# A change to a kernel

A Trainium2 kernel in Tile. Each change is traced through the code before it is run; then its result is given, and at the end why.

## The inputs

From the reference program:

~~~python
D_MODEL = 2048
BATCH = 1
SEQ = 512
DEPTH = 1
DEC_BATCH = 8
DEC_SEQ = 1
PAST_LEN = 2048
PAGE_SIZE = 128
N_META = 16
HG_WIDTH = D_MODEL // 2
AT_WIDTH = D_MODEL - HG_WIDTH
HG_DK = 128
HG_DV = 128
HG_HEADS = HG_WIDTH // HG_DV
HG_KW = HG_HEADS * HG_DK
AT_DQK = 64
AT_DV = 2 * AT_DQK
AT_HEADS = AT_WIDTH // AT_DV
AT_QKW = AT_HEADS * 2 * AT_DQK
N_BUCKETS = 32
MAX_DISTANCE = 128
MAX_EXACT = N_BUCKETS // 2
CHUNK = 64
Q_BLOCK = 128
RMS_EPS = 1e-6
NEG_INF = -1e30
PROJ_WIDTHS = [HG_KW, HG_KW, HG_WIDTH, HG_WIDTH, AT_QKW, AT_QKW, AT_WIDTH, AT_WIDTH]
D_IN = sum(PROJ_WIDTHS)
SPLIT_OFFSETS = [int(v) for v in np.cumsum(PROJ_WIDTHS)[:-1]]
kernel_name = "hymba_hgrn2_diffattn_decode_step"
_drawn_inputs = setup_inputs
def setup_inputs(seed: int = 0) -> dict:
    key = jax.random.key(seed)
    ks = jax.random.split(key, 16)
    n_pages = PAST_LEN // PAGE_SIZE
    n_phys = (5 * DEC_BATCH * n_pages + 3) // 4
    perm = jax.random.permutation(ks[5], n_phys)[:DEC_BATCH * n_pages]
    page_table = perm.reshape(DEC_BATCH, n_pages).astype(jnp.int32)
    f32 = jnp.float32
    return {
        "x_prompt": jax.random.normal(ks[0], (BATCH, SEQ, D_MODEL), f32),
        "x_sample": jax.random.normal(ks[1], (DEC_BATCH, DEC_SEQ, D_MODEL), f32),
        "cache_k": jax.random.normal(ks[2], (DEPTH, n_phys, PAGE_SIZE, AT_HEADS, 2 * AT_DQK), f32),
        "cache_v": jax.random.normal(ks[3], (DEPTH, n_phys, PAGE_SIZE, AT_HEADS, AT_DV), f32),
        "state_hgrn": 0.3 * jax.random.normal(ks[4], (DEPTH, DEC_BATCH, HG_HEADS, HG_DK, HG_DV), f32),
        "page_table": page_table,
        "meta_tokens": jax.random.normal(ks[6], (N_META, D_MODEL), f32),
        "rel_bias": 0.1 * jax.random.normal(ks[7], (N_BUCKETS, AT_HEADS), f32),
        "hgrn_lb": 0.1 * jax.random.normal(ks[8], (DEPTH + 1, HG_KW), f32),
        "norm_g": 1.0 + 0.02 * jax.random.normal(ks[9], (DEPTH, D_MODEL), f32),
        "w_in": jax.random.normal(ks[10], (DEPTH, D_MODEL, D_IN), f32) * D_MODEL ** -0.5,
        "hgrn_norm_g": 1.0 + 0.02 * jax.random.normal(ks[11], (DEPTH, HG_DV), f32),
        "diff_norm_g": 1.0 + 0.02 * jax.random.normal(ks[12], (DEPTH, AT_DV), f32),
        "diff_lambda": 0.1 * jax.random.normal(ks[13], (DEPTH, 4, AT_DQK), f32),
        "w_out": jax.random.normal(ks[14], (DEPTH, D_MODEL, D_MODEL), f32) * D_MODEL ** -0.5,
        "final_norm_g": 1.0 + 0.02 * jax.random.normal(ks[15], (D_MODEL,), f32),
    }
def setup_inputs(seed=0):
    import zlib
    import numpy as np
    out = dict(_drawn_inputs(seed))
    spreads = {}
    factors = {'rel_bias': 2.863,
     'hgrn_norm_g': 6.319,
     'diff_norm_g': 8.0,
     'diff_lambda': 8.0,
     'final_norm_g': 2.722}
    for name, (base, spread) in spreads.items():
        noise = np.random.default_rng([zlib.crc32(name.encode()), seed]).standard_normal(out[name].shape)
        drawn = base * np.exp(spread * noise) if base else spread * noise
        out[name] = __import__('jax').numpy.asarray(drawn.astype(out[name].dtype))
    for name, factor in factors.items():
        out[name] = (out[name] * factor).astype(out[name].dtype)
    return out
~~~

## The kernel

This version passes the check below. Parts that the changes do not touch are left out, as marked.

~~~python
import math
from contextlib import ExitStack
import numpy as np
import concourse.bass as bass
import concourse.tile as tile
from concourse import mybir
from concourse._compat import with_exitstack
F32 = mybir.dt.float32
F32R = mybir.dt.float32r
U32 = mybir.dt.uint32
I32 = mybir.dt.int32
AF = mybir.ActivationFunctionType
ALU = mybir.AluOpType
AX = mybir.AxisListType
P = 128
D = 2048
KC = D // P
SEQ = 512
NS = 8
NM = 16
CK = NM + SEQ + NS
CQ = SEQ + NS
S0 = SEQ
K0 = NM + SEQ
NKEY = NM + SEQ
H = 8
NPG = 16
NPHYS = 160
CHUNK = 64
EPS = 1e-6
NEG = -1e30
LAM_INIT = 0.8 - 0.6 * math.exp(-0.3 * 0)
W = 656
def rel_bucket(n):
    n = np.maximum(n, 0)
    nl = np.maximum(n, 16).astype(np.float32)
    large = 16 + (np.log(nl / np.float32(16)) / np.float32(math.log(128 / 16)) * np.float32(16)).astype(np.int32)
    return np.where(n < 16, n, np.minimum(large, 31))
def shape_constants():
# ... lines 40 to 43 left out
    scan[:, 0] = 0.0
    scan[:, NM:K0:CHUNK] = 0.0
    scan[:, K0:] = 0.0
    cst = np.concatenate([ident, pair, scan], axis=1)
    x = np.arange(W)
    dist = 400 - np.where(x < 528, x, x - W)
    strip = np.where(dist >= 0, rel_bucket(dist), 32)
    far = np.full(P, rel_bucket(np.array(129)))
    near = rel_bucket(P - np.arange(P))
    new = np.zeros(P, np.int64)
    cols = np.concatenate([strip, far, near, new])
    oh = (np.arange(33)[:, None] == cols[None, :]).astype(np.float32)
    return cst, oh
OF = W
NOH = W + 3 * P
class Counted:
    def __init__(self, eng, clock, name):
        self.eng, self.clock, self.name = eng, clock, name
# ... lines 62 to 80 left out
def ap_dtype(ap):
    return ap.dtype
@with_exitstack
def layer_kernel(ctx: ExitStack, tc: tile.TileContext, A):
    nc = tc.nc
    PSUM = bass.MemoryType.PSUM
    cp = ctx.enter_context(tc.tile_pool(name="const", bufs=1))
    big = ctx.enter_context(tc.tile_pool(name="big", bufs=1))
    wp = ctx.enter_context(tc.tile_pool(name="wp", bufs=2))
    mp = ctx.enter_context(tc.tile_pool(name="mp", bufs=1))
    sm = ctx.enter_context(tc.tile_pool(name="sm", bufs=2))
    psd = ctx.enter_context(tc.tile_pool(name="psd", bufs=3, space=PSUM))
    pst = ctx.enter_context(tc.tile_pool(name="pst", bufs=2, space=PSUM))
    pss = ctx.enter_context(tc.tile_pool(name="pss", bufs=2, space=PSUM))
    psv = ctx.enter_context(tc.tile_pool(name="psv", bufs=1, space=PSUM))
    dr = ctx.enter_context(tc.tile_pool(name="dr", bufs=1, space=bass.MemoryType.DRAM))
    clock = {"pe": 0.0, "dve": 0.0, "act": 0.0, "dma": 0.0}
    V, G, T = Counted(nc.vector, clock, "dve"), nc.gpsimd, Counted(nc.tensor, clock, "pe")
    load, store = nc.sync.dma_start, nc.scalar.dma_start
    class Act(Counted):
        def __getattr__(self, op):
            return getattr(self.eng, op) if op == "preload_act_table_set" else Counted.__getattr__(self, op)
    S = Act(nc.scalar, clock, "act")
    EXPLN = "natural_log_exp_and_others"
    S.preload_act_table_set(EXPLN)
    def tp(name):
        return pst.tile([P, 512], F32, name=name, tag="tp")
    def sc(name):
        return pss.tile([P, 512], F32, name=name, tag="sc")
    pre = ctx.enter_context(ExitStack())
    hw = pre.enter_context(tc.tile_pool(name="pre", bufs=1))
    ident = cp.tile([P, P], F32, name="ident")
# ... lines 113 to 115 left out
    def load_x(j):
        xs[j] = hw.tile([P, D], F32, name=f"x{j}", tag=f"L{j % 4}")
        load(out=xs[j], in_=A["x_prompt"][0, j * P:(j + 1) * P, :])
    grow = hw.tile([1, D], F32, name="grow", tag="grow")
    store(out=grow, in_=A["norm_g"])
    rowg = hw.tile([KC, P], F32, name="rowg", tag="rowg")
    store(out=rowg, in_=A["norm_g"][0].rearrange("(k p) -> k p", p=P))
    xs4 = hw.tile([NM + NS, D], F32, name="x4", tag="L3")
# ... lines 124 to 128 left out
    ones = cp.tile([P, P], F32, name="ones")
    G.memset(ones, 1.0)
    eps = cp.tile([P, 1], F32, name="eps")
    G.memset(eps, EPS)
    gB = hw.tile([P, D], F32, name="gB", tag="gB")
    warm = psv.tile([P, 512], F32, name="warm", tag="pv")
    def keep_warm(n):
        for _ in range(n):
            T.matmul(warm[:, :P], ones, ones, start=True, stop=True)
    GK = 4
    NPB = 6
    NG = KC // GK
    RATE = 3.0
    LEAD = 3
    def win(o):
        return A["w_in"][0, :, o * P:(o + 1) * P]
    HQ, HF, HI, HG, AQ, AK, AV, AG = (8 * i for i in range(8))
    blocks = []
    MID = NM + SEQ // 2
    hq_, hk_ = ((NM, MID), (MID, CK)), ((0, MID), (MID, CK))
    for h in range(H):
        blocks.append((f"aq{h}", win(AQ + h), hq_))
    for h in range(H):
        blocks.append((f"ak{h}", win(AK + h), hk_))
    for h in range(H):
        blocks.append((f"av{h}", win(AV + h), hk_))
    for h in range(H):
        hi_, hf_ = (f"hi{h}", win(HI + h), hk_), (f"hf{h}", win(HF + h), hk_)
        blocks += [hf_, hi_] if h == 0 else [hi_, hf_]
        blocks.append((f"hq{h}", win(HQ + h), hq_))
    for h in range(H):
        blocks.append((f"hg{h}", win(HG + h), hq_))
    for h in range(H):
        blocks.append((f"ag{h}", win(AG + h), hq_))
    NIN = len(blocks)
    LASTP = ((0, 256), (256, 384), (384, CQ))
    for n in range(KC):
        blocks.append((f"o{n}", A["w_out"][0, :, n * P:(n + 1) * P], ((0, 256), (256, CQ)) if n < KC - 1 else LASTP))
    NB = len(blocks)
    raws, parts, psums = {}, {}, {}
    def arrival(mb):
        clock["dma"] = max(clock["dma"], clock["pe"], clock["dve"]) + mb * RATE
        return clock["dma"] + 2.0
    def load_raw(i):
        b, z = divmod(i, 2)
        if b < NB:
            raws[i] = wp.tile([P, KC // 2, P], F32, name="raw", tag="raw", bufs=3)
            arrival(0.5)
            (store if i > 2 else load)(out=raws[i], in_=blocks[b][1][z * D // 2:(z + 1) * D // 2, :].rearrange("(k p) n -> p k n", p=P))
    def split(u):
# ... lines 179 to 183 left out
        hi = wp.tile([P, GK, P], F32R, name="hi", tag="hi", bufs=4)
        lo = wp.tile([P, GK, P], F32R, name="lo", tag="lo", bufs=4)
        S.copy(hi, raw)
        (V if lo_on_dve(b, g) else G).tensor_tensor(lo, raw, hi.bitcast(F32), op=ALU.subtract)
        parts[u] = (hi, lo)
        if z == 0 and i:
            load_raw(i + 2)
    def lo_on_dve(b, g):
        return b == 1 or (0 < b < 8 and g % 2 == 0) or (b >= NIN and g == 1)
    def group(u, mh, ml, only=None):
# ... lines 194 to 196 left out
        if b not in psums:
            psums[b] = [psd.tile([P, c1 - c0], F32, name="ps", tag="ps") for c0, c1 in halves]
        hi, lo = parts[u] if keep else parts.pop(u)
        for z, ((c0, c1), ps) in enumerate(zip(halves, psums[b])):
            if only not in (None, z):
                continue
            for kk in range(GK):
                k = g * GK + kk
                T.matmul(ps, hi[:, kk, :], mh[g][:, kk, c0:c1], start=k == 0, stop=False)
                T.matmul(ps, hi[:, kk, :], ml[g][:, kk, c0:c1], start=False, stop=False)
            for kk in range(GK):
                k = g * GK + kk
                T.matmul(ps, lo[:, kk, :], mh[g][:, kk, c0:c1], start=False, stop=k == KC - 1)
    load_raw(0)
    xh = [big.tile([P, GK, CK], F32R, name=f"xh{g}", tag=f"xh{g}") for g in range(NG)]
    xl = [big.tile([P, GK, CK], F32R, name=f"xl{g}", tag=f"xl{g}") for g in range(NG)]
    junk = mp.tile([P, D], mybir.dt.bfloat16, name="junk", tag="aq")
    turn = [0]
    stats = {}
    def norm_stat(j):
        n = xn[j]
        ss = stats[j] = sm.tile([P, 1], F32, name="ss", bufs=5)
        S.activation(junk[:n], xs[j][:n], AF.Square, accum_out=ss[:n])
        S.activation(ss[:n], ss[:n], AF.Ln, scale=1.0 / D, bias=eps[:n])
        S.activation(ss[:n], ss[:n], AF.Exp, scale=-0.5)
    def norm_scale(j, q):
        cs = slice(q * 512, (q + 1) * 512)
        V.scalar_tensor_tensor(xs[j][:, cs], xs[j][:, cs], stats[j], gB[:, cs], op0=ALU.mult, op1=ALU.mult)
    def to_columns(j, g):
        turn[0] += 1
        t = (tp if turn[0] % 2 else sc)("t_x")
        for kk in range(GK):
            T.transpose(t[:, kk * P:(kk + 1) * P], xs[j][:, (g * GK + kk) * P:(g * GK + kk + 1) * P], ident)
        t3 = t.rearrange("p (k c) -> p k c", c=P)
        cs = slice(NM + j * P, NM + (j + 1) * P)
        S.copy(xh[g][:, :, cs], t3)
        V.tensor_tensor(xl[g][:, :, cs], t3, xh[g][:, :, cs].bitcast(F32), op=ALU.subtract)
    load_x(2)
    load_raw(1)
# ... lines 236 to 240 left out
    for q in range(4):
        t = (tp if q % 2 else sc)("t_g")
        T.matmul(t, ones[0:1, :], grow[:, q * 512:(q + 1) * 512], start=True, stop=True)
        gb.append(t)
    tg = psd.tile([P, 512], F32, name="t_gx", tag="ps")
    T.transpose(tg[:, 0:KC], rowg, ident[:KC, :KC])
    gx = hw.tile([P, KC], F32, name="gx", tag="gx")
# ... lines 248 to 250 left out
    t = psd.tile([P, 512], F32, name="t_xs", tag="ps")
# ... lines 252 to 260 left out
    x24 = hw.tile([P, KC, 24], F32, name="x24", tag="x24")
# ... lines 262 to 264 left out
    def small_columns(g):
        for c0, c1, s0, s1 in ((0, NM, 0, NM), (K0, CK, NM, NM + NS)):
            xv = x24[:, g * GK:(g + 1) * GK, s0:s1]
            G.tensor_copy(xh[g][:, :, c0:c1], xv)
            G.tensor_tensor(xl[g][:, :, c0:c1], xv, xh[g][:, :, c0:c1].bitcast(F32), op=ALU.subtract)
# ... lines 270 to 304 left out
    rows = hw.tile([18, P], F32, name="rows", tag="rows")
# ... lines 306 to 308 left out
    oh = hw.tile([33, NOH], F32, name="oh", tag="oh")
    store(out=oh, in_=A["oh"])
    relb = hw.tile([33, H], F32, name="relb", tag="relb")
    V.memset(relb[32:33, :], NEG)
    store(out=relb[0:32, :], in_=A["rel_bias"])
    dl = hw.tile([P, 256], F32, name="dl", tag="dl")
    store(out=dl, in_=A["diff_lambda"].rearrange("a b c -> a (b c)").to_broadcast([P, 256]))
    ptab = cp.tile([1, P], I32, name="ptab")
    store(out=ptab, in_=A["page_table"].rearrange("(o s) p -> o (s p)", o=1))
    cst = cp.tile([P, P + CK], F32, name="cst")
# ... lines 319 to 321 left out
    dp = hw.tile([P, 2, 64], F32, name="dp", tag="dp")
    dlv = dl.rearrange("p (a b c) -> p a b c", a=2, b=2)
    nlam = cp.tile([P, 1], F32, name="nlam")
    lb = cp.tile([P, H], F32, name="lb")
    lb1 = cp.tile([P, H], F32, name="lb1")
    bm = cp.tile([P, 3, H], F32, name="bm")
    bdec = cp.tile([P, NPG, 2 * H], F32, name="bdec")
    b_far, b_near, b_new = bm[:, 0, :], bm[:, 1, :], bm[:, 2, :]
    rowd = dr.tile([H, W], F32, name="rowd")
    skew = dr.tile([H, P * W], F32, name="skew")
    gat = cp.tile([P, 1], F32, name="gat")
    cols = cp.tile([P, 18], F32, name="cols")
    ghg = cols[:, 16:17]
    def small_constants():
        t = tp("t_rows")
        T.transpose(t[:, :18], rows, ident[:18, :18])
        V.tensor_copy(cols, t[:, :18])
        V.tensor_scalar(gat, cols[:, 17:18], 1.0 - LAM_INIT, None, op0=ALU.mult)
        V.tensor_tensor(dp, dlv[:, :, 0, :], dlv[:, :, 1, :], op=ALU.mult)
        dsum = sm.tile([P, 2], F32, name="dsum", bufs=1)
        V.tensor_reduce(dsum, dp, axis=AX.X, op=ALU.add)
        lbm = sm.tile([P, H], F32, name="lbm", bufs=1)
        lbe = sm.tile([P, 2, H], F32, name="lbe", bufs=1)
        lbr = cols[:, 0:16].rearrange("p (r h) -> p r h", r=2)
        V.tensor_tensor(lbm, lbr[:, 0, :], lbr[:, 1, :], op=ALU.max)
        V.tensor_tensor(lbe, lbr, lbm.unsqueeze(1).to_broadcast([P, 2, H]), op=ALU.subtract)
# ... lines 348 to 350 left out
        brow = hw.tile([H, W], F32, name="brow", tag="brow")
        for c0, c1 in ((0, 512), (512, W)):
            t = tp("t_br")
            T.matmul(t[:H, :c1 - c0], relb, oh[:, c0:c1], start=True, stop=True)
            V.tensor_scalar(brow[:, c0:c1], t[:H, :c1 - c0], -1.0, None, op0=ALU.mult)
        yield
# ... lines 357 to 360 left out
        V.tensor_tensor(lb, lbe[:, 0, :], lbm, op=ALU.mult)
        V.tensor_scalar(lb1, lb, -1.0, 1.0, op0=ALU.mult, op1=ALU.add)
        yield
        store(out=rowd, in_=brow)
        t = tp("t_bm")
        for i in range(3):
            T.matmul(t[:, i * H:(i + 1) * H], oh[:, OF + i * P:OF + (i + 1) * P], relb, start=True, stop=True)
        V.tensor_copy(bm.rearrange("p m h -> p (m h)"), t[:, :3 * H])
        for c in range(2):
            bv = bdec.rearrange("p g (h c) -> p g h c", c=2)[:, :, :, c]
            V.tensor_copy(bv[:, 0:NPG - 1, :], b_far.unsqueeze(1).to_broadcast([P, NPG - 1, H]))
            V.tensor_copy(bv[:, NPG - 1, :], b_near)
        for h in range(H):
            yield
            store(out=skew[h].rearrange("(p w) -> p w", w=W), in_=rowd[h:h + 1, :].to_broadcast([P, W]))
        flag("const")
    for g in range(NG):
        group(g, xh, xl, 1)
        split(NG + g)
    aq = mp.tile([P, H, CQ], F32, name="aq")
    ak = [None] * H
    hgm = [None] * H
    akS = cp.tile([P, NS, H], F32, name="akS")
    avS = cp.tile([P, NS, H], F32, name="avS")
    oSa = cp.tile([P, NS, H], F32, name="oSa")
    oSh = cp.tile([P, H, NS], F32, name="oSh")
    wnew = cp.tile([P, NS, H], F32, name="wnew")
    snew = cp.tile([P, NS, H, 2], F32, name="snew")
    gSh = cp.tile([P, H, NS], F32, name="gSh")
    gSa = cp.tile([P, H, NS], F32, name="gSa")
    amask = [cp.tile([P, P], F32, name=f"am{i}") for i in range(2)]
    for a in amask:
        G.memset(a, 0.0)
    slot = [0]
    flags = {}
    threads = []
    pages = []
    def flag(name):
        flags[name] = slot[0]
    def spawn(gen, *after, first=False):
        threads.insert(0 if first else len(threads), [gen, list(after), 0])
    def step_threads():
        ran = False
        for th in list(threads):
            if th[2] > slot[0] or any(flags.get(f, slot[0]) >= slot[0] for f in th[1]):
                continue
            ran = True
            try:
                w = next(th[0])
                th[2] = slot[0] + (w if isinstance(w, int) else 1)
                th[1] = [] if w is None or isinstance(w, int) else [w] if isinstance(w, str) else list(w)
            except StopIteration:
                threads.remove(th)
        return ran
    UNIT, BEHIND, SOON = 1.8, 2.4, 0.0
    def fill():
        while clock["dve"] + UNIT < clock["pe"] and (done[0] >= len(ready) or ready[done[0]] < clock["pe"] + SOON) and page_step():
            pass
        clock["dve"] = max(clock["dve"], clock["pe"] - BEHIND)
    def later(slots, **k):
        def gen():
            yield slots
            store(**k)
        spawn(gen())
    qd = dr.tile([NS, H * P], F32, name="qd")
    hvd = [dr.tile([NS, P], F32, name=f"hvd{h}") for h in range(H)]
# ... lines 427 to 429 left out
    AHEAD = NPB - 1
    KA = 3
# ... lines 432 to 441 left out
    def load_pages(upto):
        while len(loaded) < min(upto, len(steps)):
            kind, s, g = steps[len(loaded)]
            i = s * NPG + g
            t = pg.tile([P, H * P], F32, name="pgt", tag="pg", bufs=NPB)
            r = nc.sync.value_load(ptab[0:1, i:i + 1], min_val=0, max_val=NPHYS - 1)
            load(out=t, in_=(ck if kind == "k" else cv)[bass.ds(r, 1), :, :].rearrange("o t c -> (o t) c"))
            loaded.append(t)
            ready.append(arrival(0.5))
    half = [0]
    qready = {}
    def load_q(s):
        if s < NS:
            qbs[s] = pg.tile([P, H * P], F32, name="qb", tag="acc" if s == 1 else "qb")
            qready[s] = arrival(0.5)
            load(out=qbs[s], in_=qd[s:s + 1, :].to_broadcast([P, H * P]))
    def page_step():
# ... lines 459 to 461 left out
        kind, s, g = steps[i]
        z = half[0]
        if z == 0:
            if kind == "k" and (flags.get("q", slot[0]) >= slot[0] or g == 0 and s >= KA and f"w{s - KA}" not in flags):
# ... lines 466 to 469 left out
            if g == 0 and kind == "k":
                scs[s] = sm.tile([P, NPG + 1, 2 * H], F32, name="scd", bufs=KA)
            elif g == 0:
                accs[s] = pg.tile([P, H, P], F32, name="acc", tag="acc")
# ... lines 474 to 480 left out
        else:
            acc, w = accs[s], ws[s]
            vt = pt.rearrange("p (h d) -> p h d", d=P)
            for h in range(z * H // 2, (z + 1) * H // 2):
                if g == 0:
                    V.tensor_scalar(acc[:, h, :], vt[:, h, :], w[:, g, h:h + 1], None, op0=ALU.mult)
                else:
                    V.scalar_tensor_tensor(acc[:, h, :], vt[:, h, :], w[:, g, h:h + 1], acc[:, h, :], op0=ALU.mult, op1=ALU.add)
        half[0] = 1 - z
        if z:
            if g == NPG - 1:
# ... lines 492 to 498 left out
            load_pages(i + 1 + AHEAD)
        return True
    def softmax_dec(s):
        sco = scs[s]
        scp = sco[:, 0:NPG, :]
        V.tensor_tensor(scp, scp, bdec, op=ALU.add)
        V.tensor_copy(sco[:, NPG, :], snew[:, s].rearrange("p h c -> p (h c)"))
        mx = sm.tile([P, 2 * H], F32, name="mx", bufs=1)
        V.tensor_reduce(mx, sco.rearrange("p g a -> p a g"), axis=AX.X, op=ALU.max)
        yield 2
        t = tp("t_mx")
        T.transpose(t[:2 * H, :P], mx, ident)
        m16 = sm.tile([2 * H, 1], F32, name="m16", bufs=1)
        V.tensor_reduce(m16, t[:2 * H, :P], axis=AX.X, op=ALU.max)
        yield 2
        t2 = tp("t_mb")
        T.matmul(t2[:, :2 * H], m16.to_broadcast([2 * H, P]), ident[:2 * H, :2 * H], start=True, stop=True)
        V.tensor_tensor(sco, sco, t2[:, :2 * H].unsqueeze(1).to_broadcast([P, NPG + 1, 2 * H]), op=ALU.subtract)
        S.activation(sco, sco, AF.Exp)
        yield 2
        rs = sm.tile([P, 2 * H], F32, name="rs", bufs=1)
        V.tensor_reduce(rs, scp.rearrange("p g a -> p a g"), axis=AX.X, op=ALU.add)
        yield 2
        t3 = tp("t_sum")
        T.matmul(t3[:, :2 * H], ones, rs, start=True, stop=True)
        cf = sm.tile([P, 2 * H], F32, name="cf", bufs=1)
        V.tensor_tensor(cf, t3[:, :2 * H], sco[:, NPG, :], op=ALU.add)
        V.reciprocal(cf, cf)
        c1 = cf.rearrange("p (h c) -> p h c", c=2)[:, :, 1]
        V.tensor_scalar(c1, c1, nlam, None, op0=ALU.mult)
        V.tensor_tensor(sco, sco, cf.unsqueeze(1).to_broadcast([P, NPG + 1, 2 * H]), op=ALU.mult)
        w = sm.tile([P, NPG, H], F32, name="wd", bufs=KA)
# ... lines 531 to 535 left out
    def pv_end(s):
        yield
        t = tp("t_o")
        for h in range(H):
            T.matmul(t[:, h:h + 1], accs[s][:, h, :], ones[:, 0:1], start=True, stop=True)
        S.copy(oSa[:, s, :], t[:, 0:H])
        flag(f"pv{s}")
    def decode_q():
        for b in range(2):
            qs = hw.tile([NS, 512], F32, name="qs", tag="t3", bufs=2)
            t = tp("t_q")
            for h in range(4):
                T.transpose(t[:NS, h * P:(h + 1) * P], aq[:, b * 4 + h, S0:S0 + NS], ident)
            S.activation(qs, t[:NS, :], AF.Copy, scale=-1.0)
            store(out=qd[:, b * 512:(b + 1) * 512], in_=qs)
# ... lines 551 to 555 left out
    def decode_snew():
        pr = sm.tile([P, NS, H], F32, name="pr", bufs=1)
        V.tensor_tensor(pr, aq[:, :, S0:S0 + NS].rearrange("p h s -> p s h"), akS, op=ALU.mult)
        yield
        for c in range(2):
            cs = slice(c * 64, (c + 1) * 64)
            t = tp("t_sn")
            T.matmul(t[:, :NS * H], ones[cs, :], pr[cs].rearrange("p s h -> p (s h)"), start=True, stop=True)
            V.tensor_tensor(snew[:, :, :, c], b_new.unsqueeze(1).to_broadcast([P, NS, H]),
                            t[:, :NS * H].rearrange("p (s h) -> p s h", h=H), op=ALU.subtract)
        flag("snew")
        yield
    def to_tok(src, h, name, tag, dst, dst_s):
        t2 = tp("t2_" + name)
        T.transpose(t2[:NM + NS, 0:P], src[:, SEQ:CK], ident)
        t = tp("t_" + name)
        for j in range(4):
            T.transpose(t[:, j * P:(j + 1) * P], src[:, j * P:(j + 1) * P], ident)
        tok = hw.tile([P, 5, P], F32, name=name, tag=tag, bufs=2)
        S.copy(tok[:NM + NS, 4, :], t2[:NM + NS, 0:P])
        S.copy(tok[:, 0:4, :].rearrange("p j d -> p (j d)"), t)
        arrival(0.25)
        store(out=dst[0, 0, 0:SEQ, h, :].rearrange("(j p) d -> p j d", p=P), in_=tok[:, 0:4, :])
        store(out=dst[0, 0, SEQ:NKEY, h, :], in_=tok[0:NM, 4, :])
        store(out=dst_s[0, :, 0, h, :], in_=tok[NM:NM + NS, 4, :])
        return tok
    def k_out(h):
        to_tok(ak[h], h, "ktok", "t5", A["k_prompt"], A["k_sample"])
        yield
    def norm_chain(o, n, g, name, sq=None):
        if sq is None:
            sq = hw.tile([P, 512], F32, name="sq", tag="t6")[:, :n]
        S.activation(sq, o, AF.Square)
        yield
        t = tp("t_" + name)
        T.matmul(t[:, :n], ones, sq, start=True, stop=True)
        S.activation(sq, t[:, :n], AF.Ln, scale=1.0 / P, bias=eps)
        S.activation(sq, sq, AF.Exp, scale=-0.5)
        yield
        fill()
        V.scalar_tensor_tensor(o, o, g, sq, op0=ALU.mult, op1=ALU.mult)
    avs = {}
    def attn_head(h):
        av = avs[h]
        strip = hw.tile([P, 528], F32, name="strip", tag="t1", bufs=2)
        flat = skew[h]
        arrival(0.25)
        load(out=strip, in_=bass.AP(tensor=flat.tensor, offset=flat.offset, ap=[[W - 1, P], [1, 528]]))
        vtok = to_tok(av, h, "vtok", "t5", A["v_prompt"], A["v_sample"])
        G.tensor_copy(avS[:, :, h], av[:, K0:CK])
        heads[h] = dict(h=h, strip=strip, vtok=vtok, nm=sm.tile([P, 3, 4], F32, name="nm"),
                        s1=sm.tile([P, 4, 2], F32, name="s1"))
        flag(f"head{h}")
        yield
    heads = {}
    def attn():
        live = {}
        for n in range(4 * H + 4):
            h, j = divmod(n, 4)
            if n < 4 * H and j == 0:
                if f"head{h}" not in flags or flags[f"head{h}"] >= slot[0]:
                    yield f"head{h}"
                head = heads[h]
            i4, i3, i2, i1 = (live.get(n - d) for d in (4, 3, 2, 1))
            if i4:
                a, jj = i4["head"], i4["j"]
                o = psv.tile([P, 512], F32, name="o", tag="pv")
                for i in range(jj + 1):
                    T.matmul(o[:, :P], a["vtok"][:, i, :], i4["wT"][:, i * P:(i + 1) * P], start=i == 0, stop=False)
                T.matmul(o[:, :P], a["vtok"][0:NM, jj + 1, :], i4["wmT"], start=False, stop=True)
                S.copy(aq[:, a["h"], jj * P:(jj + 1) * P], o[:, :P])
                if jj == 3:
                    flag(f"attn{a['h']}")
                    spawn(norm_chain(aq[:, a["h"], 0:SEQ], SEQ, gat, "ra"), f"attn{a['h']}")
                del live[n - 4]
            if i3:
                a, jj = i3["head"], i3["j"]
                L2 = (jj + 1) * P
                t = tp("t_w")
                for i in range(jj + 1):
                    T.transpose(t[:, i * P:(i + 1) * P], i3["p"][0][:, i * P:(i + 1) * P], ident)
                t2, c2 = (t, L2) if jj < 3 else (tp("t_w2"), 0)
                T.transpose(t2[:NM, c2:c2 + P], i3["p"][0][:, L2:L2 + NM], ident)
                i3["wT"] = hw.tile([P, 512], F32, name="wT", tag="t4", bufs=2)
                S.copy(i3["wT"][:, :L2], t[:, :L2])
                i3["wmT"] = sm.tile([NM, P], F32, name="wmT")
                S.copy(i3["wmT"], t2[:NM, c2:c2 + P])
            if i1:
                a, L1 = i1["head"], (i1["j"] + 1) * P + NM
                for c in range(2):
                    S.activation(i1["p"][c][:, :L1], i1["p"][c][:, :L1], AF.Exp, bias=a["nm"][:, c, i1["j"]:i1["j"] + 1], scale=-1.0,
                                 accum_out=a["s1"][:, i1["j"], c:c + 1])
            if n < 4 * H:
                L = (j + 1) * P + NM
                it = dict(head=head, j=j, p=[], sc=[], se=[])
                live[n] = it
                for c in range(2):
                    cs = slice(c * 64, (c + 1) * 64)
                    s_ = sc("sc")
                    T.matmul(s_[:, :min(L, 512)], aq[cs, h, j * P:(j + 1) * P], ak[h][cs, 0:min(L, 512)], start=True, stop=True)
                    it["sc"].append(s_)
                    if L > 512:
                        e_ = tp("se")
                        T.matmul(e_[:, :NM], aq[cs, h, j * P:(j + 1) * P], ak[h][cs, 512:L], start=True, stop=True)
                        it["se"].append(e_)
            if i2:
                a, jj = i2["head"], i2["j"]
                L1 = (jj + 1) * P + NM
                p0, p1 = i2["p"]
                r = sm.tile([P, 2], F32, name="r")
                V.reciprocal(r, a["s1"][:, jj, :])
                V.tensor_scalar(r[:, 1:2], r[:, 1:2], nlam, None, op0=ALU.mult)
                S.activation(p1[:, :L1], p1[:, :L1], AF.Copy, scale=r[:, 1:2])
            fill()
            if i2:
                V.scalar_tensor_tensor(p0[:, :L1], p0[:, :L1], r[:, 0:1], p1[:, :L1], op0=ALU.mult, op1=ALU.add)
            if n < 4 * H:
                a = head
                x0 = 384 - j * P
                for c in range(2):
                    p = hw.tile([P, NKEY], F32, name=f"p{c}", tag=f"t{2 + c}", bufs=3 - c)
                    it["p"].append(p)
                    m = 3.0e38
                    if L > 512:
                        m = a["nm"][:, 2, c:c + 1]
                        V.tensor_tensor_reduce(p[:, 512:L], it["se"][c][:, :NM], a["strip"][:, x0 + 512:x0 + L], 1.0, 3.0e38,
                                               op0=ALU.add, op1=ALU.min, accum_out=m)
                    V.tensor_tensor_reduce(p[:, :min(L, 512)], it["sc"][c][:, :min(L, 512)], a["strip"][:, x0:x0 + min(L, 512)], 1.0, m,
                                           op0=ALU.add, op1=ALU.min, accum_out=a["nm"][:, c, j:j + 1])
            yield
    fts, hvs, qes, ebs = {}, {}, {}, {}
    def tl(n, tag, bufs):
        return hw.tile([P, CK], F32, name=n, tag=tag, bufs=bufs)
    def hgrn(h):
        f = fts[h]
        kx, b = tl("hk", "t1", 2), tl("hb", "t1", 2)
        S.activation(f, f, AF.Identity, scale=lb1[:, h:h + 1], bias=lb[:, h:h + 1])
        S.activation(kx, f, AF.Identity, scale=-1.0, bias=1.0)
        S.activation(f, f, AF.Ln)
        yield f"hgrn{h - 1}" if h else None
        V.tensor_tensor_scan(b, scanm, f, 0.0, op0=ALU.mult, op1=ALU.add)
        ke, kd, eb = f, tl("kd", "t2", 3), tl("eb", "t2", 3)
        ebs[h] = eb
        S.activation(eb, b, AF.Exp)
        S.activation(ke[:, 0:K0], b[:, 0:K0], AF.Exp, scale=-1.0)
        bl = b[:, NM + CHUNK - 1:K0:CHUNK]
        G.tensor_tensor(kd[:, NM:K0].rearrange("p (c t) -> p c t", t=CHUNK), bl.unsqueeze(2).to_broadcast([P, 8, CHUNK]),
                        b[:, NM:K0].rearrange("p (c t) -> p c t", t=CHUNK), op=ALU.subtract)
        G.tensor_tensor(kd[:, 0:NM], b[:, NM - 1:NM].to_broadcast([P, NM]), b[:, 0:NM], op=ALU.subtract)
        yield
        S.activation(kd[:, 0:K0], kd[:, 0:K0], AF.Exp)
        G.tensor_tensor(ke[:, NM:K0], ke[:, NM:K0], kx[:, NM:K0], op=ALU.mult)
        yield
        G.tensor_tensor(kd[:, 0:K0], kd[:, 0:K0], kx[:, 0:K0], op=ALU.mult)
        yield f"hi{h}"
        v = hvs[h]
        t = sc("t_hv")
        T.transpose(t[:NS, 0:P], v[:, K0:CK], ident)
        T.transpose(t[:NM, P:2 * P], v[:, 0:NM], ident)
        vt = tp("t_hvt")
        for j in range(4):
            T.transpose(vt[:, j * P:(j + 1) * P], v[:, NM + j * P:NM + (j + 1) * P], ident)
        hv8 = sm.tile([NS, P], F32, name="hv8", bufs=1)
        S.copy(hv8, t[:NS, 0:P])
        store(out=hvd[h], in_=hv8)
        vkm = sm.tile([NM, 2, P], F32, name="vkm", bufs=1)
        S.copy(vkm[:, 0, :], t[:NM, P:2 * P])
        vtok = hw.tile([P, 4, P], F32, name="hvtok", tag="t5", bufs=2)
        S.copy(vtok.rearrange("p j d -> p (j d)"), vt)
        yield
        sd = pg.tile([P, NS, P], F32, name="sd", tag="pg", bufs=NPB)
        arrival(1.0)
        load(out=sd, in_=A["state_hgrn"][0, :, h].rearrange("s k v -> k s v"))
        vb = pg.tile([P, NS, P], F32, name="vb", tag="pg", bufs=NPB)
        load(out=vb, in_=hvd[h].rearrange("(o s) d -> o s d", o=1).to_broadcast([P, NS, P]))
        kt = tp("t_hkt")
        for j in range(4):
            T.transpose(kt[:, j * P:(j + 1) * P], kd[:, NM + j * P:NM + (j + 1) * P], ident)
        t = sc("t_km")
        T.transpose(t[:NM, 0:P], kd[:, 0:NM], ident)
        S.copy(vkm[:, 1, :], t[:NM, 0:P])
        ktok = hw.tile([P, 4, P], F32, name="hktok", tag="t4", bufs=2)
        S.copy(ktok.rearrange("p j d -> p (j d)"), kt)
        yield
        t = sc("t_s0")
        T.matmul(t[:, 0:P], vkm[:, 1, :], vkm[:, 0, :], start=True, stop=True)
        st = sm.tile([P, P], F32, name="st", tag="st", bufs=5)
        S.copy(st, t[:, 0:P])
        yield f"hq{h}"
        qe = qes[h]
        o = mp.tile([P, CQ], F32, name="hgm", tag=f"ak{h}")
        hgm[h] = o
        eS = eb[:, K0:CK].unsqueeze(2).to_broadcast([P, NS, P])
        kS = kx[:, K0:CK].unsqueeze(2).to_broadcast([P, NS, P])
        prev = None
        for j in range(5):
            if prev:
                am, s0, s1, jj = prev
                op = psv.tile([P, 512], F32, name="ho", tag="pv")
                T.matmul(op[:, :P], vtok[:, jj, :], am, start=True, stop=False)
                q0 = jj * P
                T.matmul(op[:, 0:CHUNK], s0, qe[:, q0:q0 + CHUNK], start=False, stop=False)
                T.matmul(op[:, CHUNK:P], s1, qe[:, q0 + CHUNK:q0 + P], start=False, stop=True)
            if j < 4:
                ks, cs = slice(NM + j * P, NM + (j + 1) * P), slice(j * P, (j + 1) * P)
                ap, u0, u1 = sc("at"), sc("up"), tp("up")
                T.matmul(ap[:, :P], ke[:, ks], qe[:, cs], start=True, stop=True)
                T.matmul(u0[:, :P], ktok[0:CHUNK, j, :], vtok[0:CHUNK, j, :], start=True, stop=True)
                T.matmul(u1[:, :P], ktok[CHUNK:P, j, :], vtok[CHUNK:P, j, :], start=True, stop=True)
            if prev:
                S.copy(o[:, jj * P:(jj + 1) * P], op[:, :P])
            prev = None
            if j < 4:
                am = amask[j % 2]
                V.copy_predicated(am, pairm, ap[:, :P])
                q0 = NM + j * P
                s0 = st
                s1 = sm.tile([P, P], F32, name="st", tag="st", bufs=5)
                V.scalar_tensor_tensor(s1, s0, eb[:, q0 + CHUNK - 1:q0 + CHUNK], u0[:, :P], op0=ALU.mult, op1=ALU.add)
                st = sm.tile([P, P], F32, name="st", tag="st", bufs=5)
                V.scalar_tensor_tensor(st, s1, eb[:, q0 + P - 1:q0 + P], u1[:, :P], op0=ALU.mult, op1=ALU.add)
                prev = (am, s0, s1, j)
            if j == 0:
# ... lines 779 to 782 left out
            if j == 4:
                arrival(0.5)
                later(2, out=A["s_prompt"][0, 0, h], in_=st)
                later(2, out=A["s_sample"][0, :, h].rearrange("s k v -> k s v"), in_=sd)
                t = tp("t_os")
                for s in range(NS):
                    T.matmul(t[:, s:s + 1], sd[:, s, :], qe[:, S0 + s:S0 + s + 1], start=True, stop=True)
                S.copy(oSh[:, h, :], t[:, 0:NS])
            yield
        flag(f"hgrn{h}")
        yield from norm_chain(o[:, 0:SEQ], SEQ, ghg, "rh")
        flag(f"hnorm{h}")
    def evac(ps, dst, name):
        for (c0, c1), p in zip(blocks[bidx[name]][2], ps):
            o_ = 0 if dst.free_size() == CK else NM
            S.activation(dst[:, c0 - o_:c1 - o_], p, AF.Copy, scale=-0.125 if name[:2] == "aq" else 1.0)
    bidx = {b[0]: i for i, b in enumerate(blocks)}
    def block_done(name, ps):
        kind, h = name[:2], int(name[2:]) if name[0] != "o" else 0
        flag(name)
        if kind == "aq":
            evac(ps, aq[:, h, :], name)
            if h == H - 1:
                spawn(decode_q(), name)
        elif kind == "ak":
            ak[h] = mp.tile([P, CK], F32, name=f"ak{h}", tag=f"ak{h}")
            evac(ps, ak[h], name)
            G.tensor_copy(akS[:, :, h], ak[h][:, K0:CK])
            spawn(k_out(h), name)
            if h == H - 1:
                spawn(decode_snew(), name)
        elif kind == "av":
            avs[h] = hw.tile([P, CK], F32, name="av", tag="t0", bufs=1)
            evac(ps, avs[h], name)
            spawn(attn_head(h), name, first=True)
            if h == 0:
                spawn(attn())
        elif kind == "hf":
            f = fts[h] = tl("hf", "t0", 1)
            for (c0, c1), p in zip(hk_, ps):
                S.activation(f[:, c0:c1], p, AF.Sigmoid)
            S.preload_act_table_set(EXPLN)
            spawn(hgrn(h), name, f"attn{h}")
        elif kind == "hi":
            hvs[h] = tl("hv", "t3", 2)
            evac(ps, hvs[h], name)
        elif kind == "hq":
            qe = qes[h] = hw.tile([P, CQ], F32, name="qe", tag="t3", bufs=2)
            eb = ebs[h]
            half = SEQ // 2
            V.tensor_tensor(qe[:, 0:half], ps[0], eb[:, NM:MID], op=ALU.mult)
            V.tensor_tensor(qe[:, half:SEQ], ps[1][:, 0:half], eb[:, MID:K0], op=ALU.mult)
            V.tensor_copy(qe[:, S0:CQ], ps[1][:, half:half + NS])
        elif kind in ("hg", "ag"):
            g = hw.tile([P, CQ], F32, name="gate", tag="t3", bufs=2)
            for (c0, c1), p in zip(hq_, ps):
                S.activation(g[:, c0 - NM:c1 - NM], p, AF.Silu)
            mix, gs = (hgm[h], gSh) if kind == "hg" else (aq[:, h, :], gSa)
            if name == blocks[NIN - 1][0]:
                for _ in gate(g, mix, gs[:, h, :], True):
                    pass
                flag("gates")
            else:
                spawn(gate(g, mix, gs[:, h, :]), name)
        else:
            out_block(int(name[1:]), ps)
    def gate(g, mix, gs, last=False):
        e = V if last else G
        e.tensor_tensor(mix[:, 0:SEQ], mix[:, 0:SEQ], g[:, 0:SEQ], op=ALU.mult)
        e.tensor_copy(gs, g[:, S0:CQ])
        yield
    mh, ml = [None] * NG, [None] * NG
    def mixed(k):
        return hgm[k] if k < H else aq[:, k - H, :]
    def mix_split(k, c0, c1):
        g, kk = divmod(k, GK)
        if mh[g] is None:
            mh[g] = big.tile([P, GK, CQ], F32R, name=f"mh{g}", tag=f"xh{g}")
            ml[g] = big.tile([P, GK, CQ], F32R, name=f"ml{g}", tag=f"xl{g}")
        hi, lo = mh[g][:, kk, c0:c1], ml[g][:, kk, c0:c1]
        S.copy(hi, mixed(k)[:, c0:c1])
        V.tensor_tensor(lo, mixed(k)[:, c0:c1], hi.bitcast(F32), op=ALU.subtract)
    def decode_norm(k0):
        o, g, gs = (oSh.rearrange("p h s -> p (h s)"), ghg, gSh) if k0 == 0 else (oSa.rearrange("p s h -> p (s h)"), gat, gSa)
        if k0:
            V.tensor_tensor(wnew, wnew, avS, op=ALU.mult)
            V.tensor_tensor(oSa, oSa, wnew, op=ALU.add)
        sq = sm.tile([P, NS * H], F32, name="sqs", bufs=1)
        yield from norm_chain(o, NS * H, g, "rs", sq)
        flag(f"dnorm{k0}")
    def decode_mix(k0):
        gs, ov = (gSh, oSh) if k0 == 0 else (gSa, oSa.rearrange("p s h -> p h s"))
        V.tensor_tensor(gs, gs, ov, op=ALU.mult)
        for g in range(2):
            gg = k0 // GK + g
            gv = gs[:, g * GK:(g + 1) * GK, :]
            V.tensor_copy(mh[gg][:, :, S0:CQ], gv)
            V.tensor_tensor(ml[gg][:, :, S0:CQ], gv, mh[gg][:, :, S0:CQ].bitcast(F32), op=ALU.subtract)
    NQ = 4
    QW = D // NQ
    xr, xsm, stat = {}, {}, {}
    def out_load(q):
        xr[q] = hw.tile([P, 4, QW], F32, name=f"xr{q}", tag=f"xr{q}")
        load(out=xr[q], in_=A["x_prompt"][0, :, q * QW:(q + 1) * QW].rearrange("(j p) d -> p j d", p=P))
        xsm[q] = hw.tile([NS, QW], F32, name=f"xsm{q}", tag=f"xsm{q}")
        load(out=xsm[q], in_=A["x_sample"][:, 0, q * QW:(q + 1) * QW])
    def out_block(n, ps):
        y = hw.tile([P, CQ], F32, name="y", tag="y", bufs=2)
        S.copy(y[:, 0:256], ps[0])
        S.copy(y[:, 256:CQ], ps[1])
        spawn(out_tok(n, y), f"o{n}")
    def squares(q, j0, j1, s):
        for j in range(j0, j1):
            square(xr[q][:, j, :], P, stat[0][:, j, q:q + 1], j % 2)
        if s:
            square(xsm[q], NS, stat[0][:NS, 4, q:q + 1], 0)
    def square(x, n, out, on_act):
        if on_act:
            junk = sc("junk")
            S.activation(junk[:n, :QW], x, AF.Square, accum_out=out)
        else:
            V.tensor_tensor_reduce(vjunk[:n], x, x, 1.0, 0.0, op0=ALU.mult, op1=ALU.add, accum_out=out)
    def add_res(n, y, j0, j1, s):
        q, c = divmod(n, KC // NQ)
        cs = slice(c * P, (c + 1) * P)
        t = tp("t_y")
        for j in range(j0, j1):
            T.transpose(t[:, j * P:(j + 1) * P], y[:, j * P:(j + 1) * P], ident)
        xc = xr[q][:, j0:j1, cs]
        V.tensor_tensor(xc, xc, t[:, j0 * P:j1 * P].rearrange("p (j d) -> p j d", d=P), op=ALU.add)
        if s:
            t = tp("t_ys")
            T.transpose(t[:NS, :P], y[:, S0:CQ], ident)
            V.tensor_tensor(xsm[q][:, cs], xsm[q][:, cs], t[:NS, :P], op=ALU.add)
    def out_tok(n, y):
        q, c = divmod(n, KC // NQ)
        add_res(n, y, 0, 4, True)
        if c == KC // NQ - 1:
            yield
            squares(q, 0, 4, True)
            yield
            gq = gfin[:, q * QW:(q + 1) * QW]
            G.tensor_tensor(xr[q], xr[q], gq.unsqueeze(1).to_broadcast([P, 4, QW]), op=ALU.mult)
            G.tensor_tensor(xsm[q], xsm[q], gq[:NS], op=ALU.mult)
        yield
    def out_last(z, ps):
        n, ql = KC - 1, NQ - 1
        c0, c1 = LASTP[z]
        j0, j1 = c0 // P, min(c1, SEQ) // P
        last = z == len(LASTP) - 1
        if z == 0:
            stat["y"] = hw.tile([P, CQ], F32, name="y", tag="y", bufs=2)
            stat["r"] = sm.tile([P, 5], F32, name="rfin", bufs=1)
            V.memset(stat["r"], 1.0)
        y, r = stat["y"], stat["r"]
        S.copy(y[:, c0:c1], ps)
        add_res(n, y, j0, j1, last)
        squares(ql, j0, j1, last)
# ... lines 941 to 944 left out
        S.activation(rs, rs, AF.Ln, scale=1.0 / D, bias=eps)
        S.activation(rs, rs, AF.Exp, scale=-0.5)
# ... lines 947 to 970 left out
    for u in range(NG, (NB - 1) * NG):
        slot[0] += 1
        b, g = divmod(u, NG)
        if b == 5 and g == 0:
# ... lines 975 to 977 left out
            pg = mid.enter_context(tc.tile_pool(name="pg", bufs=1))
            hw = mid.enter_context(tc.tile_pool(name="hw", bufs=1))
        if b == NIN and g == 0:
# ... lines 981 to 987 left out
            hw = ctx.enter_context(tc.tile_pool(name="epi", bufs=1))
            gfin = hw.tile([P, D], F32, name="gfin")
            store(out=gfin, in_=A["final_norm_g"].rearrange("(o d) -> o d", o=1).to_broadcast([P, D]))
            stat[0] = sm.tile([P, 5, NQ], F32, name="stat", bufs=1)
            out_load(0)
            vjunk = hw.tile([P, QW], F32, name="vjunk")
# ... lines 994 to 998 left out
        if b == NIN - 1 and g > 0:
            for k in range((g - 1) * GK, g * GK):
                mix_split(k, 0, SEQ)
        if g == NG - 1:
            block_done(blocks[b][0], psums.pop(b))
            if b == NIN - 1:
                for k in range(g * GK, KC):
                    mix_split(k, 0, SEQ)
        step_threads()
        fill()
# ... lines 1009 to 1019 left out
    for ins in list(nc.cur_bb.bb.instructions):
        e = ins.engine
        if e in last:
            tc.add_manual_dep(ins, last[e].name, mybir.DependencyInfo(mybir.DependencyClass.NoSync, mybir.DependencyReason.DATA),
                              reason="order of issue")
        last[e] = ins
_INS = ["x_prompt", "x_sample", "cache_k", "cache_v", "state_hgrn", "page_table", "meta_tokens", "rel_bias",
        "hgrn_lb", "norm_g", "w_in", "hgrn_norm_g", "diff_norm_g", "diff_lambda", "w_out", "final_norm_g"]
_OUTS = [("y_prompt", (1, SEQ, D)), ("y_sample", (NS, 1, D)), ("k_prompt", (1, 1, NM + SEQ, H, P)),
         ("v_prompt", (1, 1, NM + SEQ, H, P)), ("s_prompt", (1, 1, H, P, P)), ("k_sample", (1, NS, 1, H, P)),
         ("v_sample", (1, NS, 1, H, P)), ("s_sample", (1, NS, H, P, P))]
def kernel(**inputs):
# ... lines 1032 to 1037 left out
    for n, a in given.items():
        arrays[f"in_{n}"] = a
        aps[n] = nc.dram_tensor(f"in_{n}", a.shape, mybir.dt.from_np(a.dtype), kind="ExternalInput").ap()
    for n, shape in _OUTS:
        aps[n] = nc.dram_tensor(f"out_{n}", shape, F32, kind="ExternalOutput").ap()
# ... lines 1043 to 1047 left out
~~~

## The check

Each version is built for the chip and then run in the instruction-level simulator with its race detector on. The run must end, and the outputs must be finite and agree with the reference within bounds. A version can fail by a data race, a semaphore race, a deadlock, NaN or inf, wrong values, a read of memory that it has not written, or a refusal by the build. The simulator fills memory that was never written with NaN and refuses most reads of bytes that still belong to an earlier tile. Tile gives a tile its slot at its first write; tiles of one tag take their slots in the order in which the code first writes them, while other ready work may be reordered; a deadlock over slots is found when the kernel is built. The race detector takes semaphore waits and drains, with what follows from them, as order. Queue order serves between TensorE's matmuls and transposes, except in the row-tile case below; on another engine it does not order a compute instruction's write after an earlier compute instruction's read, whatever the distance. It also counts as data races, when nothing orders them, two engines on one PSUM bank and 32-partition quadrant, reads included; two matmuls from different row tiles of one tiling mode into one bank and quadrant; and two Pool instructions in which different Q7 cores both read or both write the same 16 partitions, the cores being counted from each operand's start partition. A wait on an engine's compute instruction covers its earlier compute instructions. Most reads of SBUF or PSUM bytes last written under another tensor's name are refused, padding included.

## Change 1, to the kernel above

~~~diff
--- before.py
+++ after.py
@@ -655,8 +655,9 @@
                     T.matmul(s_[:, :min(L, 512)], aq[cs, h, j * P:(j + 1) * P], ak[h][cs, 0:min(L, 512)], start=True, stop=True)
                     it["sc"].append(s_)
                     if L > 512:
-                        e_ = tp("se")
-                        T.matmul(e_[:, :NM], aq[cs, h, j * P:(j + 1) * P], ak[h][cs, 512:L], start=True, stop=True)
+                        se = tp("se") if c == 0 else se
+                        e_ = se[:, c * NM:(c + 1) * NM]
+                        T.matmul(e_, aq[cs, h, j * P:(j + 1) * P], ak[h][cs, 512:L], start=True, stop=True)
                         it["se"].append(e_)
             if i2:
                 a, jj = i2["head"], i2["j"]
@@ -678,7 +679,7 @@
                     m = 3.0e38
                     if L > 512:
                         m = a["nm"][:, 2, c:c + 1]
-                        V.tensor_tensor_reduce(p[:, 512:L], it["se"][c][:, :NM], a["strip"][:, x0 + 512:x0 + L], 1.0, 3.0e38,
+                        V.tensor_tensor_reduce(p[:, 512:L], it["se"][c], a["strip"][:, x0 + 512:x0 + L], 1.0, 3.0e38,
                                                op0=ALU.add, op1=ALU.min, accum_out=m)
                     V.tensor_tensor_reduce(p[:, :min(L, 512)], it["sc"][c][:, :min(L, 512)], a["strip"][:, x0:x0 + min(L, 512)], 1.0, m,
                                            op0=ALU.add, op1=ALU.min, accum_out=a["nm"][:, c, j:j + 1])
@@ -830,9 +831,9 @@
             qe = qes[h] = hw.tile([P, CQ], F32, name="qe", tag="t3", bufs=2)
             eb = ebs[h]
             half = SEQ // 2
-            V.tensor_tensor(qe[:, 0:half], ps[0], eb[:, NM:MID], op=ALU.mult)
-            V.tensor_tensor(qe[:, half:SEQ], ps[1][:, 0:half], eb[:, MID:K0], op=ALU.mult)
-            V.tensor_copy(qe[:, S0:CQ], ps[1][:, half:half + NS])
+            S.copy(qe[:, 0:half], ps[0])
+            S.copy(qe[:, half:CQ], ps[1])
+            (G).tensor_tensor(qe[:, 0:SEQ], qe[:, 0:SEQ], eb[:, NM:K0], op=ALU.mult)
         elif kind in ("hg", "ag"):
             g = hw.tile([P, CQ], F32, name="gate", tag="t3", bufs=2)
             for (c0, c1), p in zip(hq_, ps):
~~~

### Trace

1. The diff, hunk by hunk.
   - Hunk 1 (`attn`, `if L > 512`): one tile `se` from `tp` (pool `pst`, tag "tp", bufs=2, one bank per tile) serves both c. c=0 uses columns 0:16 and c=1 uses columns 16:32. Before, each c had its own tile.
   - Hunk 2: the first `tensor_tensor_reduce` reads `it["se"][c]` without a slice, since the stored AP is already [P, 16].
   - Hunk 3 (`block_done`, "hq"): two VectorE multiplies and one copy out of `ps` become two ScalarE copies into `qe` (tag "t3"), then one in-place GpSimd multiply by `eb[:, NM:K0]`.

2. Hunk 1, when the branch runs. `L = (j + 1) * P + NM` gives 144, 272, 400 and 528 for j = 0, 1, 2, 3. Only j=3 enters, once per head: n = 3, 7, ..., 31. There L-512 = 16 = NM, so `ak[h][cs, 512:L]` has 16 columns and so has `e_`. At c=0 `se` is freshly assigned, and c=1 reuses that name in the same loop, so it is never unbound. Shapes close.

3. Hunk 1, slots. At n=3 the issue order before the scores is: i3 is jj=0 with `t_w`, and `t2` is `t`, so one tp tile. Then `se` takes one tp tile instead of two. Its readers are the VectorE reduces later in the trip. `fill()` lies between them and runs `page_step`, part of which is left out. Demand on the two slots has fallen by one, and no new slot cycle appears in the printed lines.

4. Hunk 1, accumulate bits. Both matmuls have `start=True, stop=True`. The second clears the has_written bits of the bank over the four quadrants, but leaves data alone. Columns 0:16 keep the finished c=0 result, and no further accumulation goes there. Values would therefore be right if the two matmuls ran one after the other.

5. Hunk 1, array rows. `cs = slice(c * 64, (c + 1) * 64)`, so the four TensorE matmuls that use `cs` at n=3 are:
   - c=0: `s_` from partitions 0:64 into an sc bank.
   - c=0: `e_` from partitions 0:64 into the `se` bank, columns 0:16.
   - c=1: `s_` from partitions 64:128 into the other sc bank.
   - c=1: `e_` from partitions 64:128 into the `se` bank, columns 16:32.

   Operands start at SBUF partition 0 for c=0 and at 64 for c=1. The Trainium skill's TensorE page says that the row tile follows from where the operands start in SBUF. So the contraction is 64 rows in both, the mode is the same, and the row tiles are rows 0-63 and rows 64-127. M is 128 (`j * P:(j + 1) * P`), so each output covers partitions 0-127, all four quadrants.

6. Question: do the second and fourth instructions hit one bank and quadrant from different row tiles? `se` is [P, 512] F32, 2048 bytes, exactly one bank, and byte ranges 0:64 and 64:128 lie in it. Yes, on all four quadrants. Disjoint columns do not help: the Trainium skill's PSUM page states that two TensorE writes from different row tiles of one tiling mode into one bank × quadrant raise the collision, with error 1004 at four or more fp32 columns per matmul. Here there are 16 columns. Queue order does not serve across row tiles.

7. Question: does some semaphore wait order the two all the same? Candidates:
   - Tile's own dependency between the writes: both are TensorE instructions within one tensor, and for such a pair only queue order is given, with no semaphore.
   - The third instruction, `s_` for c=1, takes a pss slot (bufs=2). Its wait is on the readers of an earlier sc tile, here the n=2 reduces on VectorE (or a ScalarE or VectorE user of another `sc` tile). Those were issued before the c=0 `e_` matmul and do not follow from it.
   - The `se` slot wait comes at its first write, the c=0 matmul, so before the pair rather than inside it.
   - Readers of `se[:, 0:16]` on VectorE are issued after both matmuls, so they come too late to carry an order between them.
   - The NoSync edges added at the end ("order of issue") carry no semaphore.

   None separates the pair.

8. Comparison within the kernel. In `decode_snew`, the c loop takes a new `tp("t_sn")` per c. In `hgrn`, `u0, u1 = sc("up"), tp("up")` put `ktok[0:CHUNK]` and `ktok[CHUNK:P]` products into separate banks. In the `o` tile, the K=128 products and the `vtok[0:NM]` product share a bank, but those are different tiling modes. The changed pair has the same mode and one bank, so it is the flagged form. It recurs at n = 3, 7, ..., 31.

9. Hunk 2. The two operands of the reduce are `it["se"][c]` in PSUM and the strip in SBUF, so one tensor input is from PSUM, which is legal. The AP is [P, 16], output `p[:, 512:528]` is 16 wide, and the strip slice `x0 + 512:x0 + L` at x0=0 is 512:528. Each column set is written by its own matmul before the read. The c=1 matmul is issued before either reduce, and bank tracking within the tensor makes VectorE wait on TensorE. This closes.

10. Hunk 3, shapes. `hq_` is ((16, 272), (272, 536)), so ps[0] is 256 wide and ps[1] is 264. `qe[:, 0:256]` and `qe[:, 256:520]` match, and `eb[:, 16:528]` is 512 wide against `qe[:, 0:512]`. Columns 512:520 stay unscaled, as before.

11. Hunk 3, legality and order. GpSimd touches only `qe` and `eb`, both SBUF. The in-place operand has equal input and output addresses, each Q7 core staying on its own 16 partitions. ScalarE writes before GpSimd reads and `eb` is finished by ScalarE: cross-engine edges that Tile signals. Neighbouring Pool instructions (`kd`, `ke` in `hgrn`) start at partition 0 too, so cores keep their partitions. `qe` readers are the later TensorE matmuls, waiting on GpSimd. `eb` is written under the name that `ebs[h]` holds. The product is the same fp32 one. This closes.

12. Weighing. Hunks 2 and 3 hold. Hunk 1 puts two concurrent row-tile matmuls into one bank and quadrant with no wait between them, on every schedule since the issue order is fixed by the code. The forecast is a data race report on the `se` pair at the first head's j=3.

Verdict before the run: it fails with a data race (chance of passing: 4 in 100).

### Result

The version failed with a data race.

~~~text
PsumBankConflict: PSUM bank conflict (core 0): PE WRITE(se_3538) and the earlier PE WRITE(se_3538) both use PSUM bank 3, partitions 0-31, and nothing orders them: the earlier instruction is PE instruction #1919 and engine PE is only synchronized with PE instructions through #1915. PSUM collision: two Tensor Engine matmuls from different row tiles (stationary operands at SBUF partitions 0 and 64, tiling mode 64x128) write the same PSUM bank quadrant (partitions 0-127 and 0-127) without ordering. The PE array runs different row tiles of one tiling mode concurrently; on trn2 this is NRT error 1004 (PSUM_COLLISION) at 4 or more fp32 columns per matmul and silently wrong sums at 1-2 columns.
Prior Instruction I-3539 :  PE Matmult wait:S[Activation_49]>=174 out=[dt.float32@se_3538_set:[[512, 128], [1, 16]]] in=[dt.float32@ak0_1599_set+512:[[536, 64], [1, 16]], dt.float32@aq_491_set+384:[[4160, 64], [1, 128]]] start_tensor_calc=True stop_tensor_calc=True tile_size=(64, 128) tile_position=(0, 0) 
Current Instruction I-3542 :  PE Matmult out=[dt.float32@se_3538_set+16:[[512, 128], [1, 16]]] in=[dt.float32@ak0_1599_set+34816:[[536, 64], [1, 16]], dt.float32@aq_491_set+266624:[[4160, 64], [1, 128]]] start_tensor_calc=True stop_tensor_calc=True tile_size=(64, 128) tile_position=(64, 0)  update:S[PE_49]+=4
~~~

## Trying a fix

Steps 5 to 7 found this: I-3539 and I-3542 are the two `e_` matmuls, row tiles (0, 0) and (64, 0) of mode 64x128, both into `se_3538` in bank 3. A repair must put a semaphore-backed order between them; a VectorE read placed between keeps the single tile.

~~~diff
--- before.py
+++ after.py
@@ -655,9 +655,4 @@
                     T.matmul(s_[:, :min(L, 512)], aq[cs, h, j * P:(j + 1) * P], ak[h][cs, 0:min(L, 512)], start=True, stop=True)
                     it["sc"].append(s_)
-                    if L > 512:
-                        se = tp("se") if c == 0 else se
-                        e_ = se[:, c * NM:(c + 1) * NM]
-                        T.matmul(e_, aq[cs, h, j * P:(j + 1) * P], ak[h][cs, 512:L], start=True, stop=True)
-                        it["se"].append(e_)
             if i2:
                 a, jj = i2["head"], i2["j"]
@@ -680,5 +675,9 @@
                     if L > 512:
                         m = a["nm"][:, 2, c:c + 1]
-                        V.tensor_tensor_reduce(p[:, 512:L], it["se"][c], a["strip"][:, x0 + 512:x0 + L], 1.0, 3.0e38,
+                        cs = slice(c * 64, (c + 1) * 64)
+                        se = tp("se") if c == 0 else se
+                        e_ = se[:, :NM]
+                        T.matmul(e_, aq[cs, h, j * P:(j + 1) * P], ak[h][cs, 512:L], start=True, stop=True)
+                        V.tensor_tensor_reduce(p[:, 512:L], e_, a["strip"][:, x0 + 512:x0 + L], 1.0, 3.0e38,
                                                op0=ALU.add, op1=ALU.min, accum_out=m)
                     V.tensor_tensor_reduce(p[:, :min(L, 512)], it["sc"][c][:, :min(L, 512)], a["strip"][:, x0:x0 + min(L, 512)], 1.0, m,
~~~

The c=1 matmul now overwrites the 16 columns that the c=0 reduce reads, so TensorE waits for VectorE, which waited for the c=0 matmul; that chain orders the row tiles. One tp slot still serves both. The new risk is a wait cycle, but every slot release needed by the reduce stands earlier in the code. The GpSimd multiply into `qe` has not yet been reached by a run, and may hide a second fault. Chance of passing: 87 in 100.

The patched version passed the check.

The run confirms that the ordered pair passes with one "tp" tile for the two tail products of a head; the patched version was not run on a chip. An order between the two matmuls is not the only repair, as the try put it: a separate tile for each c, as before the change, needs none. The patch cures the fault. It gives up an overlap: the c=1 tail matmul waits for the c=0 tail reduce on VectorE, which stands behind any page work that `fill()` issued. Hunk 3 passed along with it, but no run tested that hunk alone. The printed code shows no other place to mend.

## Why change 1 failed

The deciding rule is that queue order does not serve TensorE writes from different row tiles of one tiling mode into one bank and quadrant. It is stated in the message and on the Trainium skill's PSUM page. Before the change, a separate `tp("se")` tile per c put the two products in different banks, so they needed no order. The message gives error 1004 at 4 or more fp32 columns per matmul, and here there are 16.

The trace in hindsight. The forecast was right. Step 6 decided it, with steps 5 and 7 supplying the row tiles and the missing wait, and these steps hold. The failing run bears out step 7: the one printed wait of the pair is on the c=0 matmul, and the c=1 matmul prints none. It also confirms the place that step 12 named, since `ak0_1599` and `aq_491_set+384` are head 0, j=3. Step 3 left `page_step` partly open, and the finding did not rest on it. Hunk 3, closed in steps 10 and 11, remains in the patched version, which passed.

To carry over. When a change packs several matmuls into one PSUM tile to save banks, compare the SBUF start partitions of their operands: starts at 0 and 64 in one tiling mode are different row tiles, and disjoint columns or queue order do not protect a shared bank and quadrant; an order between the two that rests on semaphore waits does.
